# A change to a kernel

A Trainium2 kernel in Tile. Each change is traced through the code before it is run; then its result is given, and at the end why.

## The inputs

From the reference program:

~~~python
D_MODEL = 1024
BATCH = 1
SEQ = 512
DEPTH = 2
CHUNK = 64
Q_BLOCK = 128
PLE_DIM = 256
RMS_EPS = 1e-6
SB_HEADS = 8
SB_HEAD_DIM = 64
SB_WIDTH = SB_HEADS * SB_HEAD_DIM
DA_HEADS = 4
DA_HEAD_DIM = 64
DA_V_DIM = 2 * DA_HEAD_DIM
DA_QK_WIDTH = DA_HEADS * 2 * DA_HEAD_DIM
DA_WIDTH = DA_HEADS * DA_V_DIM
ROPE_THETA = 500000.0
ROPE_DIM = DA_HEAD_DIM // 4
N_GROUPS = 4
EXPERTS_PER_GROUP = 8
N_EXPERTS = N_GROUPS * EXPERTS_PER_GROUP
TOP_K = 2
EXPERT_HIDDEN = 256
MOE_BLOCK = 256
IN_SIZES = (SB_WIDTH, SB_WIDTH, SB_WIDTH, DA_QK_WIDTH, DA_QK_WIDTH, DA_WIDTH, D_MODEL, D_MODEL)
IN_WIDTH = sum(IN_SIZES)
IN_OFFSETS = tuple(int(o) for o in np.cumsum(IN_SIZES)[:-1])
DEPTH_2 = 1
EPS = 1e-6
D_FF = 2816
MLA_HEADS = 8
MLA_Q_RANK = 384
MLA_KV_RANK = 256
MLA_NOPE = 64
MLA_ROPE = 32
MLA_V = 64
MLA_THETA = 10000.0
MLA_WIDTH = MLA_HEADS * MLA_V
DIL_HEADS = 8
DIL_HEAD_DIM = 64
DIL_PATTERNS = ((128, 1), (512, 4), (2048, 16))
DIL_WIDTH = DIL_HEADS * DIL_HEAD_DIM
def setup_inputs(seed=0):
    out = dict(first_inputs(seed))
    for name, value in second_inputs(seed + 1).items():
        if name != "x":
            out[name + "_2"] = value
    return out
def setup_inputs(seed=0):
    import zlib
    import numpy as np
    out = dict(_drawn_inputs(seed))
    spreads = {}
    factors = {'b_router_group': 3.806, 'g_ple': 4.359, 'q_norm_g_2': 6.069, 'ffn2_post_g_2': 3.583}
    for name, (base, spread) in spreads.items():
        noise = np.random.default_rng([zlib.crc32(name.encode()), seed]).standard_normal(out[name].shape)
        drawn = base * np.exp(spread * noise) if base else spread * noise
        out[name] = __import__('jax').numpy.asarray(drawn.astype(out[name].dtype))
    for name, factor in factors.items():
        out[name] = (out[name] * factor).astype(out[name].dtype)
    return out
~~~

## The kernel

This version passes the check below. Parts that the changes do not touch are left out, as marked.

~~~python
import math
from contextlib import ExitStack
from itertools import chain
import ml_dtypes
import numpy as np
import concourse.bass as bass
from concourse import mybir
F = mybir.dt.float32
R = mybir.dt.float32r
BF = mybir.dt.bfloat16
I32 = mybir.dt.int32
U32 = mybir.dt.uint32
AF = mybir.ActivationFunctionType
ALU = mybir.AluOpType
AX = mybir.AxisListType
S = 512
NT = 4
D = 1024
KT = 8
DEPTH = 2
EPS = 1e-6
NE = 32
CAP = 64
ROUNDS = S // CAP
NRAW, NMORE = 3, 5
NSPLIT = 2
# ... lines 27 to 33 stand in the diff
    return (1.0 / (np.float32(theta) ** (np.arange(half, dtype=np.float32) / np.float32(half)))).astype(np.float32)
INV1 = (np.float32(500000.0) ** (-np.arange(0, 16, 2, dtype=np.float32) / np.float32(16))).astype(np.float32)
INV2 = _inv(500000.0, 8)
INVM = _inv(10000.0, 16)
def _cols(v):
    return np.ascontiguousarray(v.reshape(-1, 128).T)
def _stat(w, kt):
    m = w.shape[1] // 128
    return w.reshape(kt, 128, m, 128).transpose(2, 1, 0, 3).reshape(m, 128, kt * 128)
def _mov(w, kt):
    n = w.shape[1]
    return w.reshape(kt, 128, n).transpose(1, 0, 2).reshape(128, kt * n)
def _pair(a, b):
    return np.concatenate([a, b], axis=-1)
def constants():
# ... lines 49 to 51 left out
    k = np.concatenate([z(p == q), z(swap), z(p % 64 == q[:, :64]), np.broadcast_to(z(1 + np.arange(CAP)[None]), (128, CAP))], axis=1)
    tri = np.concatenate([-z(p >= q), z(p < q)], axis=1)
    r = np.arange(128)
    rot = r % 64 < 16
    cst = np.stack([np.where(rot, INV1[r % 8], 0), np.where(rot, INV2[r % 8], 0), rot * np.where(r % 16 < 8, -1.0, 1.0),
                    rot, ~rot, INVM[r % 16], np.where(r % 32 < 16, -1.0, 1.0)], axis=1)
    kb = np.concatenate([z(p == q), np.where(q <= p, NEGBIG, 0.0), np.where((p < 64) & (q >= 64), NEGBIG, 0.0)], axis=1)
    d = np.arange(S)[None] - np.arange(S)[:, None]
    cnt = sum((z((d % n == 0) & (np.abs(d) <= w // 2)) for w, n in ((128, 1), (512, 4), (2048, 16))), np.zeros((S, S)))
    tiles = lambda a: a.reshape(NT, 128, S).transpose(1, 0, 2)
    f = lambda a, dt=np.float32: np.ascontiguousarray(a.astype(dt))
    return {"k32": f(k), "tri": f(tri), "cst": f(cst), "kbf": f(kb, BF16), "cnt": f(tiles(cnt), BF16),
            "neg": f(tiles(np.where(cnt == 0, NEGBIG, 0.0)), BF16)}
def layouts(i):
# ... lines 66 to 71 left out
    vec, at = [], {}
    def col(name, v):
        c = _cols(v)
        at[name] = (sum(x.shape[1] for x in vec), c.shape[1])
        vec.append(c)
# ... lines 77 to 89 left out
    wi, br, wo, pg, pw, wr, ex = [], [], [], [], [], [], []
    two = lambda t: t.reshape(-1, 2, 128, t.shape[2]).transpose(0, 2, 1, 3).reshape(-1, 128, 2 * t.shape[2])
    for l in range(DEPTH):
# ... lines 93 to 109 left out
        gu = np.concatenate([i["w_exp_gate"][l].reshape(NE, KT, 128, 256), i["w_exp_up"][l].reshape(NE, KT, 128, 256)],
                            axis=3).transpose(0, 2, 1, 3).reshape(NE, 128, 4096)
        dn = i["w_exp_down"][l].reshape(NE, 2, 128, 1024).transpose(0, 2, 1, 3).reshape(NE, 128, 2048)
        ex.append(np.concatenate([gu, dn], axis=2).reshape(NE, 128, 3, 2048).transpose(0, 2, 1, 3))
# ... lines 114 to 132 left out
    o["m_ukv"] = f(np.concatenate([_stat(i[n + "_2"][0], 2).transpose(1, 0, 2).reshape(128, 1024) for n in ("w_uk", "w_uv")],
                                  axis=1))
# ... lines 135 to 140 left out
    live = [[g, n, 0] for g, n in parts]
# ... lines 142 to 148 left out
        self.pool, self.bufs = pool, bufs
    def tile(self, shape, dt, tag, name, bufs=1):
        return self.pool.tile(shape, dt, tag=tag, name=name, bufs=self.bufs.get(tag, bufs))
class Ahead:
    def __init__(self, b, gain=None, back=None):
        self.b, self.gain, self.back = b, gain, back
        self.xs, self.t = [], 0
    def tile(self, x, square=True, quick=False):
        b, nc, t = self.b, self.b.nc, self.t
        if self.gain is not None:
            g = b.g(self.gain)[:, t:t + 1]
            hi, lo = b.pair()
            if quick:
                nc.vector.tensor_scalar(hi, x, g, None, op0=ALU.mult)
            else:
                nc.scalar.activation(hi, x, AF.Copy, scale=g)
            nc.vector.scalar_tensor_tensor(lo, x, g, hi.bitcast(F), op0=ALU.mult, op1=ALU.subtract)
            self.xs.append((hi, lo))
        if self.back is not None:
            nc.sync.dma_start(self.back[:, t], x)
        self.t += 1
        if square:
            self.square(t, x)
    def square(self, t, x):
        b, nc = self.b, self.b.nc
        if t == 0:
            self.sum = b.kp.tile([128, S], F, tag="ssq", name=b.name("ssq"), bufs=1)
            nc.scalar.activation(self.sum, x, AF.Square)
        else:
            sq = b.kp.tile([128, S], F, tag="ta", name=b.name("sq"), bufs=2)
            nc.scalar.activation(sq, x, AF.Square)
            if t == KT - 1:
                self.sums = [self.sum, sq]
            else:
                nc.vector.tensor_add(self.sum, self.sum, sq)
    def rstd(self, **kw):
        return self.b.rstd(self.sums, D, **kw)
# ... lines 186 to 190 left out
    def tile(self, x, square=True, quick=False):
        self.b.nc.sync.dma_start(self.out[:, self.t], x)
        self.t += 1
class Build:
    def __init__(self, tc, I, at, taps=None):
        self.tc, self.nc, self.I, self.at, self.taps = tc, tc.nc, I, at, taps
        self.ctx = ExitStack()
        self.uid = 0
        self.cp = self.ctx.enter_context(tc.tile_pool(name="const", bufs=1))
        self.pp = self.ctx.enter_context(tc.tile_pool(name="psum", bufs=1, space=bass.MemoryType.PSUM))
        self.used = [0] * 8
        self.banks(acc=2, s=3, t=3)
        self.dp = self.ctx.enter_context(tc.tile_pool(name="dram", bufs=1, space=bass.MemoryType.DRAM))
        self.xp = self.ctx.enter_context(tc.tile_pool(name="acts", bufs=1))
        self.wp = self.ctx.enter_context(tc.tile_pool(name="weights", bufs=1))
        self.kp = self.ctx.enter_context(tc.tile_pool(name="work", bufs=1))
        self.more, self.turn = None, 0
        self.wide = False
        self.behind = None
        self.first, self.pieces = None, {}
        self.set_users, self.set_load = [], None
    def name(self, s):
        self.uid += 1
        return f"{s}_{self.uid}"
    def table(self, which):
        ins = self.nc.scalar.preload_act_table_set(which)
        for i in self.set_users:
            self.order(ins, i)
        if self.set_load is not None and not self.set_users:
            self.order(ins, self.set_load)
        self.set_users, self.set_load = [], ins
    def order(self, later, earlier):
        self.tc.add_manual_dep(later.ins, earlier.ins.name,
                               mybir.DependencyInfo(mybir.DependencyClass.NoSync, mybir.DependencyReason.DATA),
                               reason="table sets")
    def act(self, out, in_, func, **kw):
        ins = self.nc.scalar.activation(out, in_, func, **kw)
        self.order(ins, self.set_load)
        self.set_users.append(ins)
        return ins
# ... lines 231 to 233 left out
    def pool(self, ctx, name, side="left", **bufs):
        return Pool(ctx.enter_context(self.tc.tile_pool(name=self.name(name), bufs=1, side=side, reuse_waits="tile")), bufs)
    def xtile(self, name="x"):
        return self.xp.tile([128, S], F, tag="x", name=self.name(name), bufs=KT)
    def pair(self, name="xs"):
        return (self.xp.tile([128, S], R, tag="xh", name=self.name(name + "h"), bufs=KT),
                self.xp.tile([128, S], R, tag="xl", name=self.name(name + "l"), bufs=KT))
    def banks(self, **n):
        banks = iter(range(8))
        self.rings = {tag: [next(banks) for _ in range(k)] for tag, k in n.items()}
        self.rings.setdefault("t", self.rings["s"])
        self.rings["wide"] = self.rings["acc"] + self.rings["s"]
    def acc(self):
        return self.ps("wide" if self.wide else "acc")
    def ps(self, tag):
        bank = min(self.rings[tag], key=lambda i: self.used[i])
        self.used[bank] = max(self.used) + 1
        return self.pp.tile([128, 512], F, tag=f"bank{bank}", name=self.name(tag), bufs=1)
    def load(self, ap, ring=None):
# ... lines 253 to 270 stand in the diff
        src = raw[:, c0:c0 + n]
        self.nc.scalar.copy(hi[:, :n], src)
        (lo_eng or self.nc.vector).tensor_sub(lo[:, :n], src, hi[:, :n].bitcast(F))
        return hi, lo
    def split512(self, t):
        return [w[:, :512] for w in self.split(t, 0, 512)]
    def parts(self, src, hi, lo, hi_eng=None, lo_eng=None):
        if (hi_eng or self.nc.scalar) is self.nc.scalar:
            self.nc.scalar.copy(hi, src)
        else:
            hi_eng.tensor_copy(hi, src)
        (lo_eng or self.nc.vector).tensor_sub(lo, src, hi.bitcast(F))
    def mm3(self, out, wh, wl, xh, xl, first, last):
        mm = self.nc.tensor.matmul
        mm(out, wh, xh, start=first, stop=False)
        mm(out, wh, xl, start=False, stop=False)
        mm(out, wl, xh, start=False, stop=last)
    def constants(self):
        nc, cp = self.nc, self.cp
        T = lambda shape, dt, name: cp.tile(shape, dt, name=name)
        def ld(name, dt=F, once=False):
            ap = self.I[name]
            t = T(list(ap.shape), dt, "in_" + name) if not once else self.kp.tile([128, 512], F, tag="ta", name=name, bufs=2)
            t = t[:, :ap.shape[1]]
# ... lines 295 to 298 left out
        self.ident, self.swap, self.fold, self.slots = k[:, 0:128], k[:, 128:256], k[:, 256:320], k[:, 320:320 + CAP]
# ... lines 300 to 305 left out
        self.negtri, self.before = T([128, 128], R, "negtri"), T([128, 128], R, "before")
        self.identr = T([128, 128], R, "identr")
# ... lines 308 to 316 left out
        lam = self.kp.tile([128, 512], F, tag="ta", name="lam", bufs=2)
# ... lines 318 to 330 left out
    def angles(self, name, pos, inv, sign, rows, tile):
        nc = self.nc
        ang, ps = tile(F), tile(I32)
        nc.sync.dma_start(ps, self.I[pos])
        nc.vector.tensor_copy(ang, ps)
        col = lambda c: self.cst[:, c:c + 1]
        nc.vector.tensor_scalar(ang, ang, col(inv), None, op0=ALU.mult)
        co, si = tile(F), ps.bitcast(F)
        self.trig(ang, co, si, tile(F), tile(F))
        nc.vector.tensor_scalar(si, si, col(sign), None, op0=ALU.mult)
# ... lines 341 to 350 left out
    def trig(self, ang, co, si, k, r):
# ... lines 352 to 357 left out
        c2 = float(np.float32(np.round((2 * math.pi - c1) * 2.0 ** 21) / 2.0 ** 21))
# ... lines 359 to 362 left out
        pi = 3.1415925
# ... lines 364 to 378 left out
        nc.vector.tensor_scalar(i, m.bitcast(I32), 1, None, op0=ALU.arith_shift_right)
        V = nc.vector
# ... lines 381 to 387 left out
        V.scalar_tensor_tensor(y, a, 5.0, y, op0=ALU.add, op1=ALU.mult)
# ... lines 389 to 408 left out
        nc.scalar.activation(out, pb, AF.Copy, scale=scale)
        return out
    def dense(self, acc, raw, c0, kt, xs, k0=0, first=True, last=True):
        done = 0
        while done < kt:
            n = min(kt - done, 8)
            wh, wl = self.pieces.pop((id(raw), c0), None) or self.split(raw, c0 + done * 128, n * 128)
            for j in range(n):
                k = done + j
                xh, xl = xs[k0 + k]
                s = slice(j * 128, (j + 1) * 128)
                self.mm3(acc, wh[:, s], wl[:, s], xh, xl, first and k == 0, last and k == kt - 1)
            done += n
# ... lines 422 to 427 left out
    def to_tokens(self, acc, pool):
        nc = self.nc
        raw = pool.tile([128, 512], F, tag="tsp", name=self.name("raw2"), bufs=2)
        nc.scalar.copy(raw, acc)
        pt = self.ps("t")
# ... lines 433 to 445 left out
    def roped(self, acc, scale, rb, tab, pool, tag):
        nc = self.nc
        T = lambda t: pool.tile([128, 512], F, tag=t, name=self.name(t), bufs=3)
        f, c = T("tsp"), T("ta")
        nc.vector.scalar_tensor_tensor(f, acc, scale, rb, op0=ALU.mult, op1=ALU.mult)
# ... lines 451 to 459 left out
        self.parts(f, hi, lo, lo_eng=self.nc.gpsimd)
        return hi, lo
    def sticks(self, q, k, vs, m, pool, y):
        nc = self.nc
        mm = nc.tensor.matmul
# ... lines 465 to 467 left out
        rows = [slice(64 * h, 64 * h + 64) for h in heads]
        sps = {}
        for kts in ((3, 2), (1,), (0,)):
# ... lines 471 to 483 left out
            for h, z in enumerate(zs):
                ta = pool.tile([128, 512], F, tag="ta", name=self.name("ta"), bufs=2)[:, :w]
# ... lines 486 to 511 left out
    def differential(self, q, k, vs, lam, gs, pool, y):
        nc = self.nc
        mm = nc.tensor.matmul
        (qh, ql), (kh, kl) = q, k
        at = [pool.tile([128, 512], F, tag="u", name=self.name("at"), bufs=12) for _ in range(NT)]
        for qts in ((0, 1), (2,), (3,)):
# ... lines 518 to 521 left out
            ss = [self.ps("s")[:, :w] for _ in range(2)]
# ... lines 523 to 531 left out
            st = pool.tile([128, 3, len(qts), 2], F, tag=f"dst{len(qts)}", name=self.name("dst"), bufs=2)
            es = []
            for j, s in enumerate(ss):
                e = pool.tile([128, 512], F, tag="ta", name=self.name("ta"), bufs=2)
# ... lines 536 to 542 left out
            pt = self.ps("t")
# ... lines 544 to 558 left out
        of = pool.tile([128, 512], F, tag="tw", name=self.name("tw"), bufs=2)
        nc.scalar.copy(of, o)
        sq = pool.tile([128, 512], F, tag="ta", name=self.name("ta"), bufs=2)
# ... lines 562 to 564 left out
        nc.vector.scalar_tensor_tensor(y, of, gs, rb, op0=ALU.mult, op1=ALU.mult)
    def merge(self, ya, yb, back, pool, gates, branches, tile_of, rb, bias=None):
# ... lines 567 to 572 left out
                hi = yp.tile([128, S], R, tag="yh", name=self.name("yh"), bufs=8)
                lo = yp.tile([128, S], R, tag="yl", name=self.name("yl"), bufs=8)
# ... lines 575 to 601 left out
    def mixer1(self, l, pre, back):
        nc, tc = self.nc, self.tc
        with ExitStack() as c0:
          with ExitStack() as c:
            pool = self.pool(c, "mix", ta=3, tsp=3, tw=3, **{f"sp{i}{k}": 2 for i in "hl" for k in range(3)})
            W = self.I["w_in"][l]
            xs = pre.xs
# ... lines 609 to 615 left out
            def values(c0, vs):
                vs += [U() for _ in range(NT)]
                for m in range(4):
                    if m % 2 == 0:
                        raw = self.load(W[c0 + m // 2])
                    pt = self.to_tokens(tile_of(raw, m % 2), pool)
                    for t in range(NT):
                        nc.scalar.activation(vs[t][:, m * 128:(m + 1) * 128], pt[:, t * 128:(t + 1) * 128], AF.Copy,
                                             scale=r[:, t:t + 1])
# ... lines 625 to 635 left out
            gs = pool.tile([128, 1], F, tag="gs", name=self.name("gs"), bufs=1)
# ... lines 637 to 657 left out
            for m in range(4):
                ms = slice(m * 128, (m + 1) * 128)
                parts = [(self.sticks(*qks[m], va, m, pool, ya[m]), 3)]
# ... lines 661 to 663 left out
                weave(*parts)
          self.banks(acc=2, s=3, t=3)
          with ExitStack() as c:
            pool = self.pool(c, "br")
            x, merged = self.merge(ya, yb, back, pool, lambda m: self.load(W[12 + m]), lambda m: self.load(self.I["w_br"][l, m]),
                                   tile_of, rb)
            nxt = self.before_experts(l)
            for m in range(KT):
                if m % 2 == 0:
                    raw = self.load(self.I["w_o"][l, m // 2])
                acc = self.acc()
                self.dense(acc, raw, (m % 2) * 1024, KT, merged)
                nc.vector.tensor_add(x[m], acc, x[m])
                nxt.tile(x[m])
            self.wide = False
        return x, nxt
    def before_experts(self, l):
        nc = self.nc
        V = nc.vector
        self.ct, self.ce = ExitStack(), ExitStack()
        self.behind = None
        tok = self.pool(self.ct, "tok", "right")
        early = self.pool(self.ce, "early", "right")
        B = lambda shape, dt, tag, bufs=1: early.tile(shape, dt, tag=tag, name=self.name(tag), bufs=bufs)
        wf = B([128, KT, 36], F, "wf")
        nc.sync.dma_start(wf.rearrange("p k n -> p (k n)"), self.I["w_rt"][l])
        wr = B([128, KT, 128], R, "wr")
        nc.gpsimd.memset(wr.bitcast(F), 0.0)
        V.tensor_copy(wr[:, :, 0:36], wf)
        V.tensor_sub(wr[:, :, 36:72], wf, wr[:, :, 0:36].bitcast(F))
        fold36 = B([128, 36], F, "fold36")
# ... lines 695 to 721 stand in the diff
        order = lambda: tc.manual_schedule(engines={ET.PE, ET.Activation, ET.DVE})
        chunk = lambda e, q: ahead.pop(0) if ahead else self.load(W[l, e, q])
        raws, parts = {}, {}
        def split(e, n, lo_eng=None):
            if n % 2 == 0:
                raws[e, n // 2] = chunk(e, n // 2)
# ... lines 728 to 734 stand in the diff
        turns = {}
        def other(pool, shape, dt, tag):
            turns[tag] = 1 - turns.get(tag, 1)
            return pool(shape, dt, f"{tag}{turns[tag]}")
        def gather(n, rk):
            oh = other(P, [128, NT, GR, CAP], R, "oh")[:, :, :n]
            for t in range(NT):
                V.tensor_tensor(oh[:, t], self.slots[:, None, :].to_broadcast([128, n, CAP]),
                                rk[:, t, :, None].to_broadcast([128, n, CAP]), op=ALU.is_equal)
            tags.reverse()
            xe = [self.xp.tile([128, GR, 128], R, tag=tags[0], name=self.name("xe"), bufs=KT)[:, :n] for k in range(KT)]
            rs = other(P, [128, GR, CAP], F, "rs")[:, :n]
            def steps():
                w = n * CAP
                for k in range(KT):
                    pg = self.ps("t")
                    ks = slice(k * 128, (k + 1) * 128)
                    for i, hx in enumerate(self.rows):
                        for t in range(NT):
                            mm(pg[:, i * w:(i + 1) * w], hx[:, t, ks], oh[:, t].rearrange("p e s -> p (e s)"),
                               start=(i == 0 and t == 0), stop=(i == 1 and t == NT - 1), skip_group_check=True)
                    src = pg[:, 0:2 * w].rearrange("p (i e s) -> p e i s", i=2, e=n)
# ... lines 757 to 759 left out
                    else:
                        nc.scalar.copy(dst, src)
                    yield
                pr = self.ps("t")
                for i in range(2):
                    for t in range(NT):
                        mm(pr[:, 0:n * CAP], rr[:, t, i:i + 1].to_broadcast([128, 128]), oh[:, t].rearrange("p e s -> p (e s)"),
                           start=(i + t == 0), stop=(i == 1 and t == NT - 1))
                nc.scalar.copy(rs.rearrange("p e s -> p (e s)"), pr[:, 0:n * CAP])
                yield
            return oh, xe, rs, steps()
        def hidden(xe, weights, out):
            acc = self.ps("acc")
            for k in range(KT):
                wh, wl = weights(k)
                mm(acc, xe(k), wh, start=(k == 0), stop=False)
                mm(acc, xe(k), wl, start=False, stop=(k == KT - 1))
                if k % 2:
                    yield
# ... lines 779 to 785 stand in the diff
            hid = X([128, 4, CAP], F, "hid", 2)
            V.tensor_tensor(hid, pf[:, 0:4 * CAP].rearrange("p (j s) -> p j s", j=4), rs[:, None, :].to_broadcast([128, 4, CAP]),
                            op=ALU.mult)
            act(hid[:, 0:2], hid[:, 0:2], AF.Silu)
            V.tensor_mul(hid[:, 0:2], hid[:, 0:2], hid[:, 2:4])
            yield
            ps = self.ps("s")
            for j in range(2):
                ws = [weights(j, i) for i in range(2)]
# ... lines 795 to 811 stand in the diff
                                             in_=y, in_offset=None, bounds_check=2 * S - 1, oob_is_err=False)
            for o in scat:
                tc.declare_no_dep(s.ins, o.ins, reason="each slot has a row of its own")
            scat.append(s)
        cm = ExitStack()
        cm.enter_context(order())
        with ExitStack() as c2:
# ... lines 819 to 825 stand in the diff
                mm(pl, wr[:, t], xs[t][1], start=False, stop=(t == KT - 1))
            def early():
                for t in range(KT - 2):
                    router(t)
            r = pre.rstd(between=early, cols=128)
            router(KT - 2)
            router(KT - 1)
            def to_rows():
                for k in range(KT):
                    for part, dst in zip(xs[k], self.rows):
                        pk = self.ps("s")
                        for t in range(NT):
                            ts = slice(t * 128, (t + 1) * 128)
                            mm(pk[:, ts], part[:, ts], self.identr, start=True, stop=True)
                        nc.scalar.copy(dst[:, :, k * 128:(k + 1) * 128], pk.rearrange("p (t f) -> p t f", f=128))
                        yield
            some = to_rows()
            lf = T([128, S], F, "lf")
            nc.scalar.copy(lf, pl)
            for _ in range(NPRE):
                next(some)
            pt = self.ps("t")
            for t in range(NT):
                mm(pt[:, t * 36:(t + 1) * 36], lf[0:72, t * 128:(t + 1) * 128], fold36[0:72], start=True, stop=True)
            for _ in range(2 * KT - NPRE - NPOST):
                next(some)
            L = T([128, NT, 36], F, "L")
            V.tensor_tensor(L, pt[:, 0:NT * 36].rearrange("p (t e) -> p t e", t=NT), r[:, :, None].to_broadcast([128, NT, 36]),
                            op=ALU.mult)
            V.tensor_tensor(L, L, self.brt[:, None, l * 36:(l + 1) * 36].to_broadcast([128, NT, 36]), op=ALU.add)
# ... lines 856 to 860 left out
            st = P([128, 8, NT], F, "st")
            cur = lambda a, n: a[:, :, None].to_broadcast([128, NT, n])
            row = lambda a: a[:, None, :].to_broadcast([128, NT, a.shape[-1]])
            def first(src, n, ra, mx, tag):
                V.tensor_reduce(mx, src, axis=AX.X, op=ALU.max)
                o = T([128, NT, n], F, tag)
                V.tensor_tensor(o, src, cur(mx, n), op=ALU.is_equal)
                V.tensor_mul(o, o, row(ra))
                V.tensor_reduce(st[:, 7], o, axis=AX.X, op=ALU.max)
                V.tensor_tensor(o, o, cur(st[:, 7], n), op=ALU.is_equal)
                return o
            sg = first(G, 4, ramp[:, 0:4], st[:, 0], "sg")
            V.tensor_scalar(sg, sg, -NEGBIG, NEGBIG, op0=ALU.mult, op1=ALU.add)
            em = T([128, NT, 32], F, "em")
            V.tensor_tensor(em.rearrange("p t (g e) -> p t g e", g=4), E.rearrange("p t (g e) -> p t g e", g=4),
                            sg[:, :, :, None].to_broadcast([128, NT, 4, 8]), op=ALU.add)
            s1 = first(em, 32, ramp[:, 4:36], st[:, 2], "s1")
            em2 = T([128, NT, 32], F, "em2")
            V.scalar_tensor_tensor(em2, s1, 3 * NEGBIG, em, op0=ALU.mult, op1=ALU.add)
            s2 = first(em2, 32, ramp[:, 4:36], st[:, 3], "s2")
            ar = P([128, NT, 32], R, "ar")
            V.tensor_add(ar, s1, s2)
            a = ar.bitcast(F)
            pr = self.ps("t")
            flat = lambda v: v.rearrange("p t e -> p (t e)")
            mm(pr[:, 0:128], self.before, flat(ar), start=True, stop=False, skip_group_check=True)
            for j in range(NT - 1):
                n = NT - 1 - j
                mm(pr[:, (j + 1) * 32:128].rearrange("p (t e) -> p t e", e=32), self.onesr,
                   ar[:, j:j + 1, :].to_broadcast([128, n, 32]), start=False, stop=(j == NT - 2), skip_group_check=True)
            split(0, 0, nc.gpsimd)
            rank = P([128, NT, 32], F, "rank")
            V.scalar_tensor_tensor(flat(rank), pr[:, 0:128], 1.0, flat(a), op0=ALU.add, op1=ALU.mult)
# ... lines 894 to 900 stand in the diff
            V.tensor_copy(rr[:, :, 0], r)
            V.tensor_sub(rr[:, :, 1], r, rr[:, :, 0].bitcast(F))
# ... lines 903 to 913 stand in the diff
        over = X([128, 1], I32, "over")
        def most():
            pt = self.ps("t")
            for j in range(NT):
                mm(pt[:, 0:32], self.onesr, ar[:, j], start=(j == 0), stop=(j == NT - 1))
            mx = X([128, 1], F, "most")
            V.tensor_reduce(mx, pt[:, 0:32], axis=AX.X, op=ALU.max)
            V.tensor_copy(over, mx)
        def further():
# ... lines 923 to 929 stand in the diff
                    V.tensor_scalar(rk2, rk2, float(-CAP), None, op0=ALU.add)
# ... lines 931 to 941 stand in the diff
                                nc.sync.dma_start(t, W[l, bass.ds(e, 1), q, :, i * 512:i * 512 + 512].rearrange("o p n -> (o p) n"))
                                return t
# ... lines 944 to 950 stand in the diff
                                out=rows, out_offset=bass.IndirectOffsetOnAxis(ap=idx[0:CAP, :1], axis=0),
                                in_=y[0:CAP], in_offset=None, bounds_check=2 * S - 1, oob_is_err=False)
# ... lines 953 to 975 stand in the diff
                    for _ in range(3):
                        next(first)
                    next(front)
                    split(e, 2)
                    next(first)
                    next(first)
                    next(front)
                    split(e, 3)
                    next(first)
                    next(first)
# ... lines 986 to 992 stand in the diff
                        nxt = gather(GR, rank[:, :, e0 + GR:e0 + 2 * GR])
                    next(front)
                    next(front)
                    step((0, 0, 2, 1)[i] if late else 1)
# ... lines 997 to 1004 stand in the diff
                for _ in front:
                    pass
                if e + 1 < e1:
                    split(e + 1, 1)
                if not (late and e == e0):
                    step((0, 3, 1, 2)[i] if late else (1, 1, 1, 2)[i])
# ... lines 1011 to 1022 stand in the diff
        last = run(range(0, MID), start)
# ... lines 1024 to 1063 stand in the diff
        g = pool.tile([128, S], F, tag="tg", name=self.name("tg"), bufs=4)
        self.nc.vector.tensor_mul(g, acc, rb)
        if bias is None:
            self.act(g, g, AF.Sigmoid)
        else:
            self.act(g, g, AF.Sigmoid, bias=bias)
        return g
    def embedding(self, l, tag):
        T = lambda dt: self.xp.tile([128, S], dt, tag=tag, name=self.name("pe"), bufs=KT)
        self.emb = []
        for t in range(2):
            f, hi, lo = T(F), T(R), T(R)
# ... lines 1076 to 1094 stand in the diff
            pool = self.pool(c, "ple")
            rb = self.spread(pre.rstd())
            self.table("sigmoid_and_others")
            self.wide = True
# ... lines 1099 to 1105 stand in the diff
                nc.vector.tensor_add(x[m], x[m], g)
                nxt.tile(x[m])
            self.wide = False
    def final_norm(self, x, pre, nxt):
        rb = self.spread(pre.rstd())
        g = self.g("g_final")
        for t in range(KT):
            self.nc.vector.scalar_tensor_tensor(x[t], x[t], g[:, t:t + 1], rb, op0=ALU.mult, op1=ALU.mult)
            nxt.tile(x[t])
    def post_norm(self, x, f, pre, gname, half, nxt):
        nc = self.nc
        rb = self.spread(pre.rstd(), scale=0.5 if half else 1.0)
        g = self.g(gname)
        for t in range(KT):
            nc.vector.scalar_tensor_tensor(f[t], f[t], g[:, t:t + 1], rb, op0=ALU.mult, op1=ALU.mult)
            (nc.gpsimd if t % 2 == 0 and t else nc.vector).tensor_add(x[t], x[t], f[t])
            nxt.tile(x[t], False, t < 2)
        for t in range(KT):
            nxt.square(t, x[t])
    def ffn(self, x, n, pre, nxt):
        nc = self.nc
        V = nc.vector
        NH = 22
        with ExitStack() as c:
            pool = self.pool(c, "ffn")
            xs = pre.xs
            rb = self.spread(pre.rstd())
            self.table("silu_and_others")
# ... lines 1134 to 1143 left out
                a = self.kp.tile([128, S], F, tag="ta", name=self.name("a"), bufs=2)
# ... lines 1145 to 1155 left out
            fs, sums = [], Ahead(self)
# ... lines 1157 to 1167 left out
    def softmax_pair(self, q, k, rows, vs, m, scale, pool, y, cnt=None, neg=None):
        nc = self.nc
        V = nc.vector
        mm = nc.tensor.matmul
        T = lambda shape, tag, bufs: pool.tile(shape, F, tag=tag, name=self.name(tag), bufs=bufs)
        heads = range(2)
        o = self.ps("o")
        for qt in range(NT):
# ... lines 1176 to 1179 left out
            ss = [self.ps("s") for _ in heads]
# ... lines 1181 to 1186 left out
            for h, s in enumerate(ss):
                st = T([128, 4], "sst", 4)
# ... lines 1189 to 1202 left out
                pt = self.ps("t")
# ... lines 1204 to 1214 left out
    def mixer2(self, pre, back, nxt):
        nc, tc = self.nc, self.tc
        V = nc.vector
        with ExitStack() as c0:
          xs = pre.xs
          with ExitStack() as c:
# ... lines 1221 to 1224 left out
            T = lambda shape, dt, tag, bufs: pool.tile(shape, dt, tag=tag, name=self.name(tag), bufs=bufs)
# ... lines 1226 to 1356 left out
            for m in range(4):
                parts = [heads2(m)]
# ... lines 1359 to 1362 left out
          with ExitStack() as c:
# ... lines 1364 to 1366 left out
            fs, sums = [], Ahead(self)
# ... lines 1368 to 1379 left out
def program(tc, I, O, at, taps=None, stop=None):
    b = Build(tc, I, at, taps)
    nc = tc.nc
    with b.ctx:
# ... lines 1384 to 1393 left out
        back = I["xT"]
        def begin(pre):
            for t in range(KT):
                pre.tile(x[t], False)
# ... lines 1398 to 1400 left out
        def second(x, pre):
            back = b.kept()
            nxt = Ahead(b, "mix_pre_g", back)
            b.ffn(x, "ffn1", pre, nxt)
            pre = Ahead(b, "ffn2_pre_g")
            x = b.mixer2(nxt, back, pre)
            b.ffn(x, "ffn2", pre, Store(b, O["out"]))
        if stop is None:
            pre = begin(Ahead(b, "g_mix0"))
            for l in range(DEPTH):
                x, pre = b.mixer1(l, pre, back)
                back = b.kept() if l + 1 < DEPTH else None
                nxt = Ahead(b, f"g_mix{l + 1}", back) if l + 1 < DEPTH else Ahead(b)
                b.moe(l, x, pre, nxt)
                pre = nxt
            nxt = Ahead(b, "ffn1_pre_g")
            b.final_norm(x, pre, nxt)
            second(x, nxt)
        elif stop == "mix":
            x, _ = b.mixer1(0, begin(Ahead(b, "g_mix0")), back)
# ... lines 1421 to 1432 left out
    lay, at = layouts({k: np.asarray(v) for k, v in inputs.items()})
    nc = bacc.Bacc("TRN2", target_bir_lowering=False, num_devices=1)
    I = {k: nc.dram_tensor(f"in_{k}_dram", v.shape, mybir.dt.from_np(v.dtype), kind="ExternalInput").ap()
         for k, v in lay.items()}
# ... lines 1437 to 1442 left out
~~~

## The check

Each version is built for the chip and then run in the instruction-level simulator with its race detector on. The run must end, and the outputs must be finite and agree with the reference within bounds. A version can fail by a data race, a semaphore race, a deadlock, NaN or inf, wrong values, a read of memory that it has not written, or a refusal by the build. The simulator fills memory that was never written with NaN and refuses most reads of bytes that still belong to an earlier tile. Tile gives a tile its slot at its first write; tiles of one tag take their slots in the order in which the code first writes them, while other ready work may be reordered; a deadlock over slots is found when the kernel is built. The race detector takes semaphore waits and drains, with what follows from them, as order. Queue order serves between TensorE's matmuls and transposes, except in the row-tile case below; on another engine it does not order a compute instruction's write after an earlier compute instruction's read, whatever the distance. It also counts as data races, when nothing orders them, two engines on one PSUM bank and 32-partition quadrant, reads included; two matmuls from different row tiles of one tiling mode into one bank and quadrant; and two Pool instructions in which different Q7 cores both read or both write the same 16 partitions, the cores being counted from each operand's start partition. A wait on an engine's compute instruction covers its earlier compute instructions. Most reads of SBUF or PSUM bytes last written under another tensor's name are refused, padding included.

## Change 1, to the kernel above

~~~diff
--- before.py
+++ after.py
@@ -27,7 +27,7 @@
 MID = 24
 NPOST = 2
 NPRE = 3
-AHEAD = 2
+NEMB = 3
 NEGBIG = -1e30
 BF16 = ml_dtypes.bfloat16
 def _inv(theta, half):
@@ -253,18 +253,19 @@
         if self.first is not None:
             t, self.first = self.first, None
             return t
-        if ring is None and self.more is not None:
-            self.turn = (self.turn + 1) % (NRAW + NMORE)
-        if ring == "more" or (ring is None and self.more is not None and self.turn >= NRAW):
-            t = self.more.tile([128, 2048], F, tag="more", name=self.name("more"), bufs=NMORE)
-        else:
-            t = self.wp.tile([128, 2048], F, tag="raw", name=self.name("raw"), bufs=NRAW)
+        t = self.buffer(F, ring)
         n = ap.shape[-1]
         dma = self.nc.sync.dma_start(t[:, :n], ap)
         if self.behind is not None:
             self.tc.add_manual_dep(dma.ins, self.behind.name, mybir.DependencyInfo(
                 mybir.DependencyClass.NoSync, mybir.DependencyReason.DATA), reason="behind the experts' results")
         return t
+    def buffer(self, dt, ring=None):
+        if ring is None and self.more is not None:
+            self.turn = (self.turn + 1) % (NRAW + NMORE)
+        if ring == "more" or (ring is None and self.more is not None and self.turn >= NRAW):
+            return self.more.tile([128, 2048], dt, tag="more", name=self.name("more"), bufs=NMORE)
+        return self.wp.tile([128, 2048], dt, tag="raw", name=self.name("raw"), bufs=NRAW)
     def split(self, raw, c0, n, lo_eng=None):
         hi = self.wp.tile([128, 1024], R, tag="whi", name=self.name("whi"), bufs=NSPLIT)
         lo = self.wp.tile([128, 1024], R, tag="wlo", name=self.name("wlo"), bufs=NSPLIT)
@@ -695,27 +696,30 @@
         V.tensor_add(fold36, self.ident[:, 0:36], self.ident[:, 36:72])
         self.router = wr, fold36
         self.rows = [tok.tile([128, NT, D], R, tag=tag, name=self.name(tag)) for tag in ("hth", "htl")]
+        self.out = self.dp.tile([2 * S, D], F, name=self.name("rows"))
+        zero = self.rows[0].bitcast(F)[:, 0:1]
+        nc.gpsimd.memset(zero, 0.0)
+        for i in range(4):
+            nc.sync.dma_start(self.out[i * 256:(i + 1) * 256].rearrange("(n p) d -> p n d", p=128),
+                              zero.to_broadcast([128, 2, D]))
         return Ahead(self, f"g_ffn{l}")
     def moe(self, l, x, pre, nxt):
         with ExitStack() as c:
             self.more = self.pool(c, "more")
             self.turn = NRAW - 1
-            with ExitStack() as c2:
-                gates, rows = self.experts(l, pre, c2)
-            emb = self.embed(l, c)
-            pre = Ahead(self, f"g_ple{l}")
-            self.combine(x, gates, rows, pre)
+            xs, pre = pre, Ahead(self, f"g_ple{l}")
+            emb = self.experts(l, x, xs, pre, c)
             self.ple(l, x, emb, pre, nxt)
             self.more = None
         return x
-    def experts(self, l, pre, c):
+    def experts(self, l, x, pre, ple, cl):
         nc, tc = self.nc, self.tc
         mm = nc.tensor.matmul
         V = nc.vector
         W = self.I["w_ex"]
+        c = ExitStack()
         pool = self.pool(c, "plan")
         P = lambda shape, dt, tag, bufs=1: pool.tile(shape, dt, tag=tag, name=self.name(tag), bufs=bufs)
-        gates = self.kp.tile([128, 2, NT], F, tag="gates", name=self.name("gates"), bufs=1)
         wr, fold36 = self.router
         xs = pre.xs
         ET = mybir.EngineType
@@ -728,7 +732,7 @@
                 if n == 2:
                     raws[e, 2] = chunk(e, 2)
             parts[e, n] = self.split(raws[e, n // 2], n % 2 * 1024, 1024, lo_eng)
-        rows = self.dp.tile([2 * S, D], F, name=self.name("rows"))
+        rows = self.out
         scat = []
         GR = 4
         tags = ["xh", "xl"]
@@ -779,7 +783,7 @@
             gu = X([128, 512], F, "gu", 2)
             nc.scalar.copy(gu, acc)
             out.append(gu)
-        def result(gu, rs, weights, y, act):
+        def result(gu, rs, gs, weights, y, act):
             pf = self.ps("t")
             for j in range(4):
                 mm(pf[:, j * CAP:(j + 1) * CAP], gu[:, j * 128:(j + 1) * 128], self.fold, start=True, stop=True)
@@ -795,17 +799,20 @@
                 for i in range(2):
                     mm(ps[i * CAP:(i + 1) * CAP], hid[:, j], ws[i], start=(j == 0), stop=(j == 1), skip_group_check=True)
             yield
-            nc.scalar.copy(y[:, 0:512], ps[0:CAP])
-            V.tensor_copy(y[:, 512:1024], ps[CAP:2 * CAP])
+            nc.scalar.activation(y[:, 0:512], ps[0:CAP], AF.Copy, scale=gs[0:CAP])
+            V.tensor_scalar(y[:, 512:1024], ps[CAP:2 * CAP], gs[CAP:2 * CAP], None, op0=ALU.mult)
         def places(oh, i, col, n):
             pi = self.ps("t")
             for t in range(NT):
-                mm(pi[:, 0:2], oh[:, t, i:i + 2].rearrange("p e s -> p (e s)"), col(t), start=(t == 0), stop=(t == NT - 1))
-            idx = X([128, 1], I32, "idx", 3)
+                mm(pi[:, 0:6], oh[:, t, i:i + 2].rearrange("p e s -> p (e s)"), col(t).rearrange("p e i -> p (e i)"),
+                   start=(t == 0), stop=(t == NT - 1))
+            idx, gs = X([128, 1], I32, "idx", 3), X([128, 2], F, "gs", 2)
             for j in range(n):
                 ss = slice(j * CAP, (j + 1) * CAP)
-                V.tensor_scalar(idx[ss], pi[ss, j:j + 1], -1.0, 4096.0, op0=ALU.mult, op1=ALU.add)
-            return idx
+                for h in range(2):
+                    V.tensor_reduce(gs[h * CAP:(h + 1) * CAP, j:j + 1], pi[ss, 3 * j + 1:3 * j + 3], axis=AX.X, op=ALU.add)
+                V.tensor_scalar(idx[ss], pi[ss, 3 * j:3 * j + 1], -1.0, 4096.0, op0=ALU.mult, op1=ALU.add)
+            return idx, gs
         def scatter(y, idx):
             n = y.shape[0]
             s = nc.gpsimd.indirect_dma_start(out=rows, out_offset=bass.IndirectOffsetOnAxis(ap=idx[0:n, :1], axis=0),
@@ -819,7 +826,7 @@
             late = self.pool(c2, "late")
             T = lambda shape, dt, tag, bufs=1: late.tile(shape, dt, tag=tag, name=self.name(tag), bufs=bufs)
             ahead = [self.load(W[l, i // 3, i % 3], "more" if i < NMORE else "raw") for i in range(NMORE + NRAW)]
-            self.table("silu_and_others")
+            self.table("natural_log_exp_and_others")
             pl = self.ps("acc")
             def router(t):
                 mm(pl, wr[:, t], xs[t][0], start=(t == 0), stop=False)
@@ -894,7 +901,7 @@
             nxt = gather(GR, rank[:, :, 0:GR])
             for _ in some:
                 pass
-            ge = P([128, NT, 4], F, "ge")
+            ge = T([128, NT, 4], F, "ge")
             V.tensor_tensor(ge, G, cur(st[:, 0], 4), op=ALU.subtract)
             V.tensor_sub(st[:, 4], st[:, 3], st[:, 2])
             rr = P([128, NT, 2], R, "rr")
@@ -903,11 +910,23 @@
             base = T([128, NT], F, "base")
             nc.gpsimd.iota(base, pattern=[[-256, NT]], base=4096, channel_multiplier=-2, allow_small_or_imprecise_dtypes=True)
             V.tensor_tensor(em, a, cur(base, 32), op=ALU.mult)
-            dest = P([128, NT, 32], R, "dest")
-            V.tensor_sub(dest, em, s2)
+            give = P([128, NT, 32, 3], R, "give")
+            V.tensor_sub(give[:, :, :, 0], em, s2)
             split(0, 1)
             start = nxt[3]
             next(start)
+            self.act(ge, ge, AF.Exp)
+            self.act(st[:, 4], st[:, 4], AF.Exp)
+            self.table("silu_and_others")
+            V.tensor_reduce(st[:, 1], ge, axis=AX.X, op=ALU.add)
+            V.scalar_tensor_tensor(st[:, 5], st[:, 4], 1.0, st[:, 1], op0=ALU.add, op1=ALU.mult)
+            V.reciprocal(st[:, 5], st[:, 5])
+            V.tensor_mul(st[:, 6], st[:, 5], st[:, 4])
+            V.tensor_tensor(s1, s1, cur(st[:, 5], 32), op=ALU.mult)
+            V.tensor_tensor(s2, s2, cur(st[:, 6], 32), op=ALU.mult)
+            V.tensor_add(s1, s1, s2)
+            V.tensor_copy(give[:, :, :, 1], s1)
+            V.tensor_sub(give[:, :, :, 2], s1, give[:, :, :, 1].bitcast(F))
         self.ce.close()
         exp = self.pool(c, "exp")
         X = lambda shape, dt, tag, bufs=1: exp.tile(shape, dt, tag=tag, name=self.name(tag), bufs=bufs)
@@ -923,7 +942,7 @@
             v = nc.values_load(over[0:1, 0:1], min_val=0, max_val=S)
             with tc.If(v > CAP):
                 rk2 = X([128, NT, NE], F, "rk2")
-                rc, dc = X([128, NT, 2], F, "rc"), X([128, NT, 2], R, "dc")
+                rc, dc = X([128, NT, 2], F, "rc"), X([128, NT, 2, 3], R, "dc")
                 nc.gpsimd.memset(rc, -1.0)
                 V.tensor_copy(rk2, rank)
                 with tc.For_i(1, ROUNDS, 1) as rnd:
@@ -931,11 +950,11 @@
                     with tc.If(v > rnd * CAP):
                         with tc.For_i(0, NE, 1) as e:
                             V.tensor_copy(rc[:, :, 0:1], rk2[:, :, bass.ds(e, 1)])
-                            V.tensor_copy(dc, dest[:, :, bass.ds(e, 1)].bitcast(F).to_broadcast([128, NT, 2]))
+                            V.tensor_copy(dc, give[:, :, bass.ds(e, 1), :].bitcast(F).to_broadcast([128, NT, 2, 3]))
                             oh, xe, rs, steps = gather(2, rc)
                             for _ in steps:
                                 pass
-                            idx = places(oh, 0, lambda t: dc[:, t], 1)
+                            idx, gs = places(oh, 0, lambda t: dc[:, t], 1)
                             y = other(X, [128, D], F, "y")
                             def piece(q, i):
                                 t = self.kp.tile([128, S], F, tag="ta", name=self.name("piece"), bufs=2)
@@ -944,7 +963,7 @@
                             out = []
                             for _ in hidden(lambda k: xe[k][:, 0], lambda k: self.split512(piece(k // 4, k % 4)), out):
                                 pass
-                            for _ in result(out[0], rs[:, 0], lambda j, i: piece(2, 2 * j + i), y[0:CAP],
+                            for _ in result(out[0], rs[:, 0], gs[:, 0:1], lambda j, i: piece(2, 2 * j + i), y[0:CAP],
                                             nc.scalar.activation):
                                 pass
                             nc.gpsimd.indirect_dma_start(
@@ -953,23 +972,45 @@
                 tags.reverse()
                 for t in ("oh", "rs", "y"):
                     turns[t] = 1 - turns[t]
+        who, rest = [], []
+        def kept(oh):
+            self.ct.close()
+            last = self.pool(cl, "last", "right")
+            self.last = lambda shape, tag, dt=F, bufs=1: last.tile(shape, dt, tag=tag, name=self.name(tag), bufs=bufs)
+            for i in range(0, GR, 2):
+                po = self.ps("t")
+                for t in range(NT):
+                    mm(po[:, t * 128:(t + 1) * 128], oh[:, t, i:i + 2].rearrange("p e s -> p (e s)"), self.identr,
+                       start=True, stop=True)
+                w = self.last([128, S], "who", R, 2)
+                nc.scalar.copy(w, po)
+                who.append(w)
+        def end(y):
+            buf = self.buffer(R)
+            for i in range(2):
+                fs = slice(i * 512, i * 512 + 512)
+                self.parts(y[:, fs], buf[:, fs], buf[:, 1024 + i * 512:1536 + i * 512])
+            rest.append((buf[:, 0:1024], buf[:, 1024:2048], who[len(rest)]))
         def run(experts, first, y=None, idx=None):
             nonlocal nxt
             out, back = [], iter(())
             e0, e1 = experts.start, experts.stop
             for e in experts:
                 i = e % GR
+                ending = e + GR >= NE
                 if i == 0:
                     oh, xe, rs, _ = nxt
                     late = e0 == e and first
                     nxt = None
                     if not late:
                         nxt = gather(GR, rank[:, :, e + GR:e + 2 * GR]) if e + GR < NE else None
-                    if e + GR >= NE:
+                    if ending:
                         self.embedding(l, tags[1])
                 def step(n=1):
                     for _ in range(n if nxt else 0):
                         next(nxt[3], None)
+                def where():
+                    return places(oh, i, lambda t: give[:, t, e:e + 2], 2)
                 front = hidden(lambda k: xe[k][:, i], lambda k: [w[:, k % 2 * 512:k % 2 * 512 + 512] for w in parts[e, k // 2]], out)
                 done = None
                 if late and e == e0:
@@ -986,7 +1027,9 @@
                 else:
                     if e % 2 == 0:
                         done = y, idx
-                        idx = places(oh, i, lambda t: dest[:, t, e:e + 2], 2)
+                        idx, gs = where()
+                        if e == NE - GR:
+                            kept(oh)
                         y = other(X, [128, D], F, "y")
                     split(e, 2)
                     if late and i == 1:
@@ -997,8 +1040,10 @@
                     split(e, 3)
                     for _ in back:
                         pass
-                    if done:
+                    if done and e <= NE - GR:
                         scatter(*done)
+                    elif done:
+                        end(done[0])
                 next(front)
                 if e + 1 < e1:
                     split(e + 1, 0)
@@ -1011,12 +1056,18 @@
                 else:
                     next(first)
                     y = other(X, [128, D], F, "y")
-                back = result(out.pop(), rs[:, i], lambda j, i, e=e: raws[e, 2][:, j * 1024 + i * 512:j * 1024 + i * 512 + 512],
+                    idx, gs = where()
+                if e > NE - GR:
+                    next(fill, None)
+                back = result(out.pop(), rs[:, i], gs[:, i % 2:i % 2 + 1],
+                              lambda j, i, e=e: raws[e, 2][:, j * 1024 + i * 512:j * 1024 + i * 512 + 512],
                               y[i % 2 * CAP:i % 2 * CAP + CAP], self.act)
                 next(back)
                 if late and e == e0:
-                    idx = places(oh, i, lambda t: dest[:, t, e:e + 2], 2)
                     most()
+            if e1 == NE:
+                next(fill, None)
+                next(fill, None)
             for _ in back:
                 pass
             return y, idx
@@ -1024,40 +1075,39 @@
         cm.close()
         ahead = [self.load(W[l, MID + i // 3, i % 3]) for i in range(NRAW + NMORE)]
         further()
+        emb = []
+        fill = self.embed(l, emb, cl)
         with order():
             split(MID, 0)
             split(MID, 1)
-            scatter(*run(range(MID, NE), None, *last))
-        self.table("natural_log_exp_and_others")
-        self.act(ge, ge, AF.Exp)
-        V.tensor_reduce(st[:, 1], ge, axis=AX.X, op=ALU.add)
-        self.act(st[:, 4], st[:, 4], AF.Exp)
-        V.scalar_tensor_tensor(st[:, 5], st[:, 4], 1.0, st[:, 1], op0=ALU.add, op1=ALU.mult)
-        V.reciprocal(gates[:, 0], st[:, 5])
-        V.tensor_mul(gates[:, 1], gates[:, 0], st[:, 4])
-        self.ct.close()
-        return gates, rows
-    def combine(self, x, gates, rows, nxt):
-        nc = self.nc
-        with ExitStack() as c:
-            pool = self.pool(c, "comb")
+            y, _ = run(range(MID, NE), None, *last)
+            end(y)
+            c.close()
+            dma = None
             for t in range(NT):
-                yt = pool.tile([128, 2, D], F, tag="yt", name=self.name("yt"), bufs=NT)
+                yt = self.last([128, 2, D], "yt", F, 3)
                 dma = nc.sync.dma_start(yt, rows[t * 256:(t + 1) * 256].rearrange("(p k) d -> p k d", k=2))
                 for half in range(2):
                     a, b = (yt[:, i, half * 512:half * 512 + 512] for i in range(2))
-                    nc.scalar.activation(a, a, AF.Copy, scale=gates[:, 0, t:t + 1])
-                    nc.vector.scalar_tensor_tensor(b, b, gates[:, 1, t:t + 1], a, op0=ALU.mult, op1=ALU.add)
+                    nc.gpsimd.tensor_add(a, a, b)
                     pt = self.ps("s")
                     for j in range(4):
-                        nc.tensor.transpose(pt[:, j * 128:(j + 1) * 128], b[:, j * 128:(j + 1) * 128], self.ident)
+                        nc.tensor.transpose(pt[:, j * 128:(j + 1) * 128], a[:, j * 128:(j + 1) * 128], self.ident)
                     for j in range(4):
                         xt = x[half * 4 + j][:, t * 128:(t + 1) * 128]
-                        nc.vector.tensor_add(xt, pt[:, j * 128:(j + 1) * 128], xt)
-                    if t == NT - 1:
-                        for j in range(4):
-                            nxt.tile(x[half * 4 + j])
-        self.behind = dma.ins
+                        V.tensor_add(xt, pt[:, j * 128:(j + 1) * 128], xt)
+            self.behind = dma.ins
+            for j in range(KT):
+                js = slice(j * 128, (j + 1) * 128)
+                acc = self.ps("s")
+                for i, (yh, yl, w) in enumerate(rest):
+                    mm(acc, yh[:, js], w, start=(i == 0), stop=False)
+                    mm(acc, yl[:, js], w, start=False, stop=(i == 1))
+                for _ in range(2):
+                    next(fill, None)
+                V.tensor_add(x[j], acc, x[j])
+                ple.tile(x[j])
+        return emb
     def kept(self):
         return self.dp.tile([128, KT, S], F, name=self.name("back"))
     def sigmoid_of(self, acc, rb, pool, bias=None):
@@ -1076,19 +1126,27 @@
             self.nc.sync.dma_start(f, self.I["pT"][l, :, t])
             self.parts(f, hi, lo)
             self.emb.append((hi, lo))
-    def embed(self, l, c):
+    def embed(self, l, emb, c):
         nc = self.nc
-        pool = self.pool(c, "emb", "right")
         pw = self.load(self.I["w_pw"][l])
-        emb = []
+        pool = None
         for m in range(KT):
-            acc = self.acc()
-            self.dense(acc, pw, m * 256, 2, self.emb)
-            e = pool.tile([128, S], F, tag="emb", name=self.name("emb"), bufs=KT)
+            acc = self.ps("acc")
+            w = self.kp.tile([128, 512], R, tag="ta", name=self.name("pw"), bufs=2)
+            wh, wl = w[:, 0:256], w[:, 256:512]
+            self.parts(pw[:, m * 256:(m + 1) * 256], wh, wl)
+            for k in range(2):
+                self.mm3(acc, wh[:, k * 128:(k + 1) * 128], wl[:, k * 128:(k + 1) * 128], *self.emb[k], k == 0, k == 1)
+                if k == 0:
+                    yield
+            if m < NEMB:
+                e = self.last([128, S], "emb", F, NEMB)
+            else:
+                pool = pool or self.pool(c, "emb")
+                e = pool.tile([128, S], F, tag="emb", name=self.name("emb"), bufs=KT - NEMB)
             nc.scalar.copy(e, acc)
             emb.append(e)
-        self.ahead = [self.load(self.I["w_pg"][l, m]) for m in range(AHEAD)]
-        return emb
+            yield
     def ple(self, l, x, emb, pre, nxt):
         nc = self.nc
         with ExitStack() as c:
@@ -1099,7 +1157,7 @@
             for m in range(KT):
                 acc = self.acc()
                 if m % 2 == 0:
-                    pg = self.ahead.pop(0) if self.ahead else self.load(self.I["w_pg"][l, m // 2])
+                    pg = self.load(self.I["w_pg"][l, m // 2])
                 self.dense(acc, pg, (m % 2) * 1024, KT, pre.xs)
                 g = self.sigmoid_of(acc, rb, pool)
                 nc.vector.tensor_mul(g, g, emb[m])
~~~

### Trace

1. Hunks in order.
 - `AHEAD` becomes `NEMB = 3`.
 - `load` gains `buffer(dt, ring)`, on the same tags raw (3) and more (5).
 - `before_experts` allocates DRAM `self.out` and zeroes it by four DMAs from `rows[0]`.
 - `moe` merges experts, embedding and combine.
 - `dest` becomes `give` [128,4,32,3]; gates are computed early, with Exp before Silu.
 - `places` also returns `gs`; `result` scales by it.
 - `kept`/`end` keep the last two pairs (experts 28..31) on chip: `who`, ring buffers, a right pool `last`.
 - `embed` becomes a generator `fill`.
 - `combine` is inlined, with a matmul for the last pairs.

2. Zeroing. `rows[0].bitcast(F)[:, 0:1]` is [128,1,1024], memset whole, then broadcast to [128,2,1024]. Four DMAs of 256 rows cover 1024 = 2*S rows. `to_rows` later overwrites that tile, a WAR that Tile tracks. Are the zeros needed? Tokens of experts 28..31 no longer reach `rows` in round 0, so their rows must read as 0, and they do. Could a scatter land before the zeros? The first scatter has a tracked WAW on `rows`; the no-dep declarations cover only scatter against scatter, all on the Pool queue, which waits before dispatching the first.

3. Gates. `st[:,4]` is the second logit less the first, and Exp of it is e. `st[:,5]` = 1/((1+e)·sum) and `st[:,6]` = that times e, the old gate pair. `give[...,0] = em - s2` stands before `s2` is scaled, and DVE is in the manual schedule. Then s1·g1+s2·g2 goes into hi (column 1) and lo (column 2). Every element of `give` is written. `ge`, `s1`, `s2`, `em` and `base` sit in `late` and are last used inside that block. Both Exp calls follow the natural_log_exp load; the silu load is ordered behind them through `set_users`, and every later Silu in run 1 behind that load. The body of `rstd` is left out; no printed line makes it depend on the silu set.

4. `places`. Stationary `oh[:, t, i:i+2]` gives 128 rows, moving `give[:, t, e:e+2]` is [128,2,3] flattened to 6. Row block j takes columns 3j..3j+2. For j=1: partitions 64..127, columns 4:6 summed into `gs[0:64,1]` and `gs[64:128,1]`. Is the partition shift 64→0 on VectorE legal? The old `V.tensor_copy(y[:, 512:1024], ps[CAP:2 * CAP])` shifts likewise for even experts, and starts are quadrant multiples. One PSUM input, fp32 output: legal. The index is 4096 − column 0 as before; an empty slot gives 4096, beyond 1023, so it is dropped.

5. `result`. ACT reads `ps[0:64]` with scale `gs[0:64]`; DVE reads `ps[64:128]` with `gs[64:128]`. The Trainium skill says different quadrants of one bank may be accessed at once. Each scalar starts on its input's partitions. With `gs` bufs=2: the pair (e,e+1) is last read in the trip of e+2, after the second `gs` is made; e+4 reuses the first slot, whose readers are already behind it. Run 2 starts at e=24, even, so `gs` is bound there. At e=0 `where()` now precedes `result`, as it must.

6. `further`. `dc` [128,4,2,3] is filled from `give[:, :, ds(e,1), :]` by broadcast; `places(...,1)` writes column 0 of `gs` in both halves, and `gs[:, 0:1]` is what is read. Experts 28..31 in later rounds scatter to `rows`, so nothing is counted twice with the kept pairs.

7. `kept` at e=28 closes `tok`. Are all gathers done? The gather for 28..31 is created at e=24 and needs 9 steps (8 tiles and the `rs` row); trips 24..27 give 2+2+2+3 = 9. `self.rows` is dead. On the right side `early` was closed before, so LIFO holds. `who` is `oh` transposed: [(e,s), token], exact in R.

8. `end`. At e=28 done = pair (26,27), scattered. At e=30 pair (28,29) after `back` is drained, so its y is complete; pair (30,31) after the run. `who[len(rest)]` gives 0, then 1. Partition (i%2)·64+slot matches `who`'s (e,s).

9. Ring slots in run 2. The turned loads of run 1 number 72−8 = 64, so the turn is again 2 and position 0 is "more". Chunks up to (30,0) are positions 0..18, pw is 19 (more), (30,1),(30,2) are 20,21, first `end` 22 (raw), (31,0) 23 (raw), (31,1),(31,2) 24,25, last `end` 26 (more). The last positions in more: 19,20,24,25,26, five of five; in raw: 21,22,23. Position 26 needs one free slot in more: the last uses of 16, 17 and 18 are over, and 24 and 25 take only two. The four w_pg loads come after the rest matmuls. No cycle.

10. `fill`. Two yields per m, 16 in all. Calls: e=29,30,31 and two after the loop, five before `c.close()`; the fifth stops at m=2, k=0. The left pool `emb` opens at m=3, on the eighth call, after `plan` and `exp` are closed, so left LIFO holds. `self.last` and `self.emb` exist from e=28. The combine loop supplies 16 more calls, so all eight entries exist.

11. Does the open `acc` bank collide with `hidden`? hidden 29 takes X, embed m0 Y, hidden 30 X, embed m0 closes, hidden 31 Y, embed m1 X, m2 Y. No hidden writes into an open group. `kp` tag "ta" (2): one live weight tile plus one `sq` at most while `fill` runs; `fill` ends at j=5, before the last `sq` is kept.

12. Suspicion: `ple.tile` allocates xh/xl pairs while the embedding still holds four of eight slots in one tag. Both `f` tiles are free after their parts. Pairs j=0..3 fill the other four. At j=4 fifteen calls are done, which is m7 k=0, the last use of (h0,l0): two slots free. At j=5 `fill` is finished and h1,l1 free. Slots come from the free pool at first write, so j=4..7 get slots released by earlier code. A rigid rotation would have needed h0 at j=3, after thirteen calls, but Tile allocates from free slots, so this closes.

13. Combine. Pool adds two SBUF halves, all from partition 0; no PSUM operand. Transposes use `a`; DVE adds PSUM to x. Four matmuls per j, start on the first, stop on the last. `x[j]` is complete before `ple.tile(x[j])`. yt has 3 slots; the fourth DMA waits for the first's readers.

14. Space. `last` holds yt 24 KiB, who 4, emb 6: 34 KiB in place of `tok`'s 32 KiB while `plan` (+1 KiB net) and `exp` are open. The constants are left out, so the total cannot be formed. `early`, about 5 KiB, is gone by then.

15. Weighing. No certain fault was found. The riskiest access is the xh/xl reuse in step 12, closed by `next(fill, None)` running twice before each `ple.tile(x[j])`. The remaining risk is the 2 to 3 KiB of SBUF growth against an unseen total. The forecast is a pass.

Verdict before the run: it passes the check (chance of passing: 75 in 100).

### Result

The version passed the check.

## Why change 1 passed

A near version deadlocked:

~~~text
DeadlockException: Deadlock detected!
Tile whi_1556_6980 (needed by I-6982, InstTensorCopy from kernel.py::273) is waiting for a slot of tag 'whi' of pool 'weights' (bufs=2); all of that tag's slots are held by whi_1549_6963, whi_1552_6973.
Tile yt_1611_7225 (needed by I-7226, InstDMACopy from kernel.py::1089) is waiting for a slot of tag 'yt' of pool 'last_1518' (bufs=3); all of that tag's slots are held by yt_1602_7159, yt_1605_7181, yt_1608_7203.
If the tiles on a line above must be live at the same time, raise bufs= for their tag or give some of them another tag.
  line 1495, in kernel: with tile.TileContext(nc) as tc:
~~~

From that version to this one:

~~~diff
--- before.py
+++ after.py
@@ -1104,9 +1104,8 @@
                     mm(acc, yh[:, js], w, start=(i == 0), stop=False)
                     mm(acc, yl[:, js], w, start=False, stop=(i == 1))
-                next(fill, None)
+                for _ in range(2):
+                    next(fill, None)
                 V.tensor_add(x[j], acc, x[j])
                 ple.tile(x[j])
-            for _ in fill:
-                pass
         return emb
     def kept(self):
@@ -1134,5 +1133,7 @@
         for m in range(KT):
             acc = self.ps("acc")
-            wh, wl = self.split(pw, m * 256, 256)
+            w = self.kp.tile([128, 512], R, tag="ta", name=self.name("pw"), bufs=2)
+            wh, wl = w[:, 0:256], w[:, 256:512]
+            self.parts(pw[:, m * 256:(m + 1) * 256], wh, wl)
             for k in range(2):
                 self.mm3(acc, wh[:, k * 128:(k + 1) * 128], wl[:, k * 128:(k + 1) * 128], *self.emb[k], k == 0, k == 1)
~~~

It holds mainly because `embed` takes its weight pieces from `ta`, in `w = self.kp.tile([128, 512], R, tag="ta", ...)`, and not from `whi`/`wlo`.

Code and message give the rule. `whi` has `NSPLIT = 2` slots, first written in code order, and `order()` manually schedules PE, Activation and DVE. In trip e=29 the code runs `split(e + 1, 0)`, then `split(e + 1, 1)`, then the first `next(fill, None)`. The near version's third split there would need the slot of `parts[30, 0]`. Only expert 30's `hidden` matmuls release it, and on PE they stand behind embed's own matmul, which needs that third split.

The names fit: whi_1549 and wlo; `gu`; whi_1552 and wlo; the `pw` buffer; `acc`; then whi_1556. The waiting yt_1611 is likely a consequence, since the readers of the three `yt` tiles that hold the slots stand later in the code than the stuck split.

With `ta`, the tile of m=2 needs only m=0's, whose matmuls come earlier. The two calls of `fill` per j guard another place: x pair 4 needs a slot that h0 or l0 releases at m=7, k=0, the fifteenth call. One call per j would reach only ten by then. That alone was not run, and the message does not name it.

On a chip. No chip run of this version is shown, and a pass in the simulator leaves that open.

The trace in hindsight. Step 12 recounts correctly: 5 + 10 calls by j=4 is m=7, k=0, as the trace says, so the reuse it calls riskiest is closed by `for _ in range(2):`, though the near version's message is about `whi` and not about that reuse. Step 11 counted `ta` (2) correctly, but no step asked whether a piece drawn inside the manual order could wait on later PE work, which is the point the near version's message shows. The ring count in step 9 recounts correctly: turn 2, positions 18 to 26, five of five in "more". The pass settles the space doubt of steps 14 and 15. Step 3 leaned on the left-out body of `rstd`, and step 14 on left-out constants.

To carry over. When a generator's work is woven into a manually ordered loop, check for each tile it takes from a shared tag that the slot's release stands earlier in code order than the generator's own instruction on the same engine.
